# A change to a kernel

A Trainium2 kernel in Tile for eight cores. Each change is traced through the code before it is run; then its result is given, and at the end why.

## The inputs

From the reference program:

~~~python
D_MODEL = 1024
BATCH = 1
SEQ = 1024
DEPTH = 1
HEAD_DIM = 64
N_FOX_HEADS = 8
N_SB_HEADS = 8
FOX_WIDTH = N_FOX_HEADS * HEAD_DIM
SB_WIDTH = N_SB_HEADS * HEAD_DIM
MIX_WIDTH = FOX_WIDTH + SB_WIDTH
IN_COLS = 3 * FOX_WIDTH + 3 * SB_WIDTH + N_FOX_HEADS
Q_BLOCK = 128
N_MEM = 256
N_MEM_HEADS = 4
MEM_HEAD_DIM = D_MODEL // N_MEM_HEADS
D_FF = ((8 * D_MODEL // 3 + 255) // 256) * 256
CONV_WIDTH = 3
EPS = 1e-6
kernel_name = "hybrid_fox_stickbreak_memxattn_convffn"
_drawn_inputs = setup_float32
def setup_float32(seed: int = 0) -> dict:
    key = jax.random.key(0)
    ks = jax.random.split(key, 24)
    f32 = jnp.float32
    def nrm(k, shape, fan_in):
        return jax.random.normal(k, shape, f32) * (fan_in ** -0.5)
    def gain(k, shape):
        return 1.0 + 0.02 * jax.random.normal(k, shape, f32)
    return {
        "x": jax.random.normal(ks[0], (BATCH, SEQ, D_MODEL), f32),
        "mem": jax.random.normal(ks[1], (BATCH, N_MEM, D_MODEL), f32),
        "attn_norm_g": gain(ks[2], (DEPTH, D_MODEL)),
        "w_in": nrm(ks[3], (DEPTH, D_MODEL, IN_COLS), D_MODEL),
        "b_forget": jnp.linspace(1.0, 6.0, N_FOX_HEADS, dtype=f32)[None, :]
                    + 0.1 * jax.random.normal(ks[4], (DEPTH, N_FOX_HEADS), f32),
        "fox_out_g": gain(ks[5], (DEPTH, FOX_WIDTH)),
        "sb_out_g": gain(ks[6], (DEPTH, SB_WIDTH)),
        "w_out": nrm(ks[7], (DEPTH, MIX_WIDTH, D_MODEL), MIX_WIDTH),
        "xattn_norm_g": gain(ks[8], (DEPTH, D_MODEL)),
        "mem_norm_g": gain(ks[9], (DEPTH, D_MODEL)),
        "w_mq": nrm(ks[10], (DEPTH, D_MODEL, D_MODEL), D_MODEL),
        "w_mkv": nrm(ks[11], (DEPTH, D_MODEL, 2 * D_MODEL), D_MODEL),
        "w_mo": nrm(ks[12], (DEPTH, D_MODEL, D_MODEL), D_MODEL),
        "ffn_norm_g": gain(ks[13], (DEPTH, D_MODEL)),
        "w_up": nrm(ks[14], (DEPTH, D_MODEL, 2 * D_FF), D_MODEL),
        "conv_w": nrm(ks[15], (DEPTH, CONV_WIDTH, 2 * D_FF), CONV_WIDTH),
        "conv_b": 0.02 * jax.random.normal(ks[16], (DEPTH, 2 * D_FF), f32),
        "w_down": nrm(ks[17], (DEPTH, D_FF, D_MODEL), D_FF),
        "final_norm_g": gain(ks[18], (D_MODEL,)),
    }
def setup_float32(seed=0):
    import zlib
    import numpy as np
    out = dict(_drawn_inputs(seed))
    spreads = {}
    factors = {'attn_norm_g': 2.669,
     'fox_out_g': 5.226,
     'sb_out_g': 5.088,
     'xattn_norm_g': 8.0,
     'mem_norm_g': 8.0,
     'ffn_norm_g': 4.772,
     'conv_b': 4.984,
     'final_norm_g': 2.903}
    for name, (base, spread) in spreads.items():
        noise = np.random.default_rng([zlib.crc32(name.encode()), seed]).standard_normal(out[name].shape)
        drawn = base * np.exp(spread * noise) if base else spread * noise
        out[name] = __import__('jax').numpy.asarray(drawn.astype(out[name].dtype))
    for name, factor in factors.items():
        out[name] = (out[name] * factor).astype(out[name].dtype)
    return out
def setup_inputs():
    return {k: jnp.asarray(v).astype(jnp.bfloat16) for k, v in setup_float32(0).items()}
~~~

## The kernel

This version passes the check below.

~~~python
import numpy as np
import concourse.bass as bass
import concourse.tile as tile
from concourse import mybir
BF = mybir.dt.bfloat16
F32 = mybir.dt.float32
F16 = mybir.dt.float16
ACT = mybir.ActivationFunctionType
ALU = mybir.AluOpType
AX = mybir.AxisListType
RG = [list(range(8))]
EPS = 1e-6
NEG = -1.0e30
D = 1024
NF = 44
EIGHT = ("core_a", "core_b", "hbm")
HEAD = ("core_a", "core_b")
PLAN = """
~8 cnG xsq0A gaP gaeV xsq1A xep0V xpw0G xjr0V xmm0P xsq2A xep1V xpw1G xc0V xsq3A xep2G xpw2G xjr1V
xjr2V ~4 xmm1P xsq4A xep3V xpw3G xmm2P xc1V xsq5A xep4G xpw4G xjr3V wg0V ~2 xmm3P xc2A xep5G xpw5G
xjr4V wg1G xjr5V xc3A ~2 xmm5P xc5V xsq6A xmm4P q1P xc4V xsq7A xep6G xpw6G wg2G xjr6V xep7V xmm6P
qx1V msqA k1P xc6V qe1A mepV xpw7G mpwG xjr7V xmm7P ke1A ocG mjrV opV xc7A Z5P v3P v2P kp5A ve3A
mmmP sc5V ve2A k0P sb5G wq1P ke0A gnP wqe1A q0P gneA meV v0P qe0A qx0V kv1P ve0A kv0P kve1A fb0P
kve0A Z2P fbe0A Z0P kp2A v6P kp0A sc2V F4P fb1P ve6A Z1P fbe1A v1P sc0V sb2G kp1A v7P ve1A Z3P ve7A
v5P kp3A T2P sc1V sb0G ve5A Z4P aT2A v4P kp4A T5P odP ve4A Z6P odeV kp6A PV2P aT5V ob2A Z7P sb1G
sc4V T0P kp7A tbA wq0P PV5P wqe0V g1A sb4G ob5A aT0A g1vV fa1P sc6V fa0P fae1V sb6G T4P g2P fae0V
aT4A F0P g2eA sc7V sndG g3P T6P g3eA sc3V PV4P sb7G gb1P aT6A ob4A gb0P ge1A sb3G mx4V T7P PV0P ge0A
dm4V S14P ob0V aT7A F1P mx0V ex14A PV7P T1P ob7A aT1A mx1V F2P PV6P ob6A PV1P dm0V F3P dm1V ob1A
mx2V S01P S00P ex01A T3P mx3V ex00A F5P aT3A mx5V F7P PV3P dm2V oxP ob3A dm5V dm3V mx7V S06P oxeA
dm7V S04P ex06A S03P ex04A S07P ex03A S05P ex07A S02P ex05A S15P F6P ex02A O03P mx6V ex15A dm6V O01P
rd03V os03A S16P rd01V os01A S17P ex16A O02P ex17A O00P rd02V os02A rd00V O13P rd13V os00A O11P
os13A rd11V O12P ot0P os11A rd12V O10P oe0A rd10V os10A os12A ot1P oe1A
"""
def input_shard_spec():
    return {
        "b_forget": (None, EIGHT),
        "mem": (None, "hbm", None),
        "w_mq": (None, None, HEAD),
        "w_mo": (None, HEAD, None),
    }
def kernel(tc, ins, outs):
    nc = tc.nc
    out = outs[0]
    pid = nc.partition_id()
    hid = pid // 2
    x = ins["x"][0]
    w_in = ins["w_in"][0]
    mem = ins["mem"][0]
    w_mq = ins["w_mq"][0]
    w_mkv = ins["w_mkv"][0]
    w_mo = ins["w_mo"][0]
    w_out = ins["w_out"][0]
    w_up = ins["w_up"][0]
    w_down = ins["w_down"][0]
    conv_w = ins["conv_w"][0]
    conv_b = ins["conv_b"][:, :]
    from contextlib import ExitStack
    top = ExitStack()
    with top:
        cst = top.enter_context(tc.tile_pool(name="cst", bufs=1))
        sml = top.enter_context(tc.tile_pool(name="sml", bufs=1))
        big = top.enter_context(tc.tile_pool(name="big", bufs=1))
        K = 1024
        WUP_AT = [0, 8, 16, 24, 48, 32, 40, 61, 69]
        WDN_AT = [77, 81, 85, 89, 93, 97, 101, 105, 109, 113, 117]
        gp = nc.gpsimd
        SYNC, NOSYNC = mybir.DependencyClass.Sync, mybir.DependencyClass.NoSync
        def after(inst, others, cls=NOSYNC):
            for o in others:
                tc.add_manual_dep(inst.ins, o.ins.name, mybir.DependencyInfo(cls, mybir.DependencyReason.DATA))
            return inst
        table = {"load": None, "used": []}
        def tables(name):
            ld = nc.scalar.preload_act_table_set(name)
            after(ld, table["used"] + ([table["load"]] if table["load"] else []))
            table["load"], table["used"] = ld, []
        def act(*a, **k):
            i_ = after(nc.scalar.activation(*a, **k), [table["load"]])
            table["used"].append(i_)
            return i_
        tables("sigmoid_and_others")
        bulk = []
        def bulk_load(**k):
            i_ = nc.sync.dma_start(**k)
            if len(bulk) >= 3:
                after(i_, [bulk[-3]], SYNC)
            bulk.append(i_)
        P1 = [[1, 128]]
        def const(name, dt, shape=(128, 128), pool=cst):
            return pool.tile(list(shape), dt, name=name)
        onesh = const("onesh", F16)
        gp.memset(onesh[:], 1.0)
        jh = const("jh", F16)
        gp.affine_select(out=jh[:], in_=onesh[:], pattern=P1, compare_op=ALU.is_equal, fill=0.0,
                         base=-127, channel_multiplier=1)
        identh = const("identh", F16)
        gp.affine_select(out=identh[:], in_=onesh[:], pattern=P1, compare_op=ALU.is_equal, fill=0.0,
                         base=0, channel_multiplier=-1)
        mhalf = const("mhalf", F32, (128, 1))
        nc.vector.memset(mhalf[:], -0.5)
        xown = sml.tile([128, D], BF, name="xown")
        xoT = sml.tile([128, 8, 128], BF, name="xoT")
        presb = sml.tile([128, 128], F32, name="presb")
        wout = big.tile([128, 8, D], BF, name="wout", offset=81 * K)
        a_all = big.tile([128, 8, 8, 128], F16, name="a_all", offset=97 * K)
        b_all = big.tile([128, 8, D], F16, name="b_all", offset=113 * K)
        oT = sml.tile([128, 8, 128], F16, name="oT")
        oTr = sml.tile([128, 8, 128], F16, name="oTr")
        gT = cst.tile([128, 84], F32, name="gT")
        cwT = cst.tile([128, 132], F32, name="cwT")
        gfin = cst.tile([128, D], BF, name="gfin")
        ab = ExitStack()
        pa = ab.enter_context(tc.tile_pool(name="pa", bufs=1))
        wk = ab.enter_context(tc.tile_pool(name="wk", bufs=2))
        psA = ab.enter_context(tc.tile_pool(name="psA", bufs=1, space=bass.MemoryType.PSUM))
        Es = []
        for n in range(2):
            E = pa.tile([128, D + 1], F32, name=f"E{n}")
            nc.vector.memset(E[:, 0:1], 1.0)
            Es.append(E)
        def tr_ps():
            return psA.tile([128, 8, 128], F16, name="trp", tag="tr", bufs=1)
        def mm_ps():
            return psA.tile([128, 512], F32, name="mmp", tag="mm", bufs=3)
        def s_ps():
            return psA.tile([128, D], F32, name="sp", tag="s", bufs=2)
        xs = big.tile([128, 8, D], BF, name="xs", offset=16 * K)
        xT = big.tile([128, 8, D], F16, name="xT", offset=32 * K)
        wi = big.tile([128, 8, 385], BF, name="wi", offset=48 * K)
        wis = big.tile([128, 8, 385], F16, name="wis", offset=54 * K + 64)
        g0 = pa.tile([8, 128], BF, name="g0")
        g1 = pa.tile([76, 128], BF, name="g1")
        g2 = pa.tile([88, 128], BF, name="g2")
        g3 = pa.tile([44, 128], BF, name="g3")
        def rows(ap):
            return ap.flatten().rearrange("(a b) -> a b", b=128)
        def load_x(t):
            nc.sync.dma_start(out=xs[:, t, :], in_=x[t * 128:(t + 1) * 128, :])
        def load_wi(slot, j):
            nc.sync.dma_start(out=wi[:, :, slot * 64:slot * 64 + 64],
                              in_=w_in[:, bass.ds(pid * 64 + 512 * j, 64)].rearrange("(k p) c -> p k c", p=128))
        nc.scalar.dma_start(out=g0[:], in_=rows(ins["attn_norm_g"][:, :]))
        bfg = sml.tile([128, 1], BF, name="bfg")
        nc.scalar.dma_start(out=bfg[:], in_=ins["b_forget"][:, :].broadcast_to([128, 1]))
        for t in range(6):
            load_x(t)
        for slot, j in ((0, 0), (1, 3), (2, 1), (3, 4)):
            load_wi(slot, j)
        for t in range(6, 8):
            load_x(t)
        load_wi(4, 5)
        load_wi(5, 2)
        nc.sync.dma_start(out=wi[:, :, 384:385], in_=w_in[:, bass.ds(pid + 3072, 1)].rearrange("(k p) c -> p k c", p=128))
        ms = pa.tile([128, D], BF, name="ms")
        wq = big.tile([128, 8, 256], BF, name="wq", offset=61 * K)
        wkv = big.tile([128, 8, 2, 256], BF, name="wkv", offset=65 * K)
        wo = big.tile([128, 2, D], BF, name="wo", offset=73 * K)
        nc.sync.dma_start(out=ms[:], in_=mem[:, :])
        nc.sync.dma_start(out=xown[:], in_=x[bass.ds(pid * 128, 128), :])
        for j in range(2):
            nc.sync.dma_start(out=wkv[:, :, j, :],
                              in_=w_mkv[:, bass.ds(hid * 256 + 1024 * j, 256)].rearrange("(k p) c -> p k c", p=128))
        nc.sync.dma_start(out=wq[:], in_=w_mq.rearrange("(k p) c -> p k c", p=128))
        for i, n in enumerate(("xattn_norm_g", "mem_norm_g", "ffn_norm_g")):
            nc.sync.dma_start(out=g1[8 * i:8 * i + 8, :], in_=rows(ins[n][:, :]))
        nc.sync.dma_start(out=g1[24:32, 0:64], in_=ins["fox_out_g"][:, :].flatten().rearrange("(a b) -> a b", b=64))
        nc.sync.dma_start(out=g1[24:32, 64:128], in_=ins["sb_out_g"][:, :].flatten().rearrange("(a b) -> a b", b=64))
        nc.sync.dma_start(out=g1[32:76, :], in_=rows(conv_b))
        cw = rows(conv_w)
        nc.sync.dma_start(out=g2[:], in_=cw[0:88, :])
        nc.sync.dma_start(out=g3[:], in_=cw[88:132, :])
        nc.sync.dma_start(out=wo[:], in_=w_mo.rearrange("(k p) c -> p k c", p=128))
        for h2 in range(2):
            nc.sync.dma_start(out=wout[64 * h2:64 * h2 + 64, :, :],
                              in_=w_out[512 * h2:512 * h2 + 512, :].rearrange("(r p) c -> p r c", p=64))
        nc.sync.dma_start(out=gfin[:], in_=ins["final_norm_g"][:].rearrange("(o d) -> o d", o=1).broadcast_to([128, D]))
        wup = {}
        def load_up(c, pool):
            t_ = pool.tile([128, 8, 2, 256], BF, name=f"wup{c}", **({"offset": WUP_AT[c] * K} if c < 9 else {}))
            for g in range(2):
                bulk_load(out=t_[:, :, g, :],
                          in_=w_up[:, g * 2816 + c * 256:g * 2816 + c * 256 + 256].rearrange("(k p) c -> p k c", p=128))
            wup[c] = t_
        for c in range(2):
            load_up(c, big)
        onesb = const("onesb", BF)
        nc.vector.memset(onesb[:], 1.0)
        onesf = const("onesf", F32)
        nc.vector.memset(onesf[:], 1.0)
        epsx = const("epsx", F32, (128, 1))
        nc.vector.memset(epsx[:], EPS / 1024)
        epsc = const("epsc", F32, (128, 1))
        nc.vector.memset(epsc[:], EPS)
        meanb = const("meanb", BF)
        nc.vector.memset(meanb[:], 1.0 / 1024)
        zb = const("zb", BF)
        nc.vector.memset(zb[:], 0.0)
        mqks = const("mqks", BF)
        mqk = const("mqk", BF)
        mkq = const("mkq", BF)
        cumt = const("cumt", F32)
        identf = const("identf", F32)
        half = const("half", BF)
        hm8 = const("hm8", F32, (128, 8))
        hm = const("hm", F32, (128, 1))
        g_attn = cst.tile([128, 8], F32, name="g_attn")
        ncb = big.tile([128, D], F32, name="ncb", offset=48 * K)
        junk = wk.tile([128, D], BF, name="junk", tag="junk", bufs=1)
        rx = sml.tile([128, 8], F32, name="rx")
        qT = pa.tile([128, 2, D], F16, name="qT")
        nc.vector.memset(qT[64:128, 0, :], 0.0)
        nc.vector.memset(qT[0:64, 1, :], 0.0)
        kT = pa.tile([128, D], F16, name="kT")
        vv = pa.tile([128, 8, 129], F16, name="vv")
        nc.vector.memset(vv[:, :, 128:129], 1.0)
        bf32 = sml.tile([128, 1], F32, name="bf32")
        nc.vector.tensor_copy(bf32[:], bfg[:])
        tt = sml.tile([128, 8], F32, name="tt")
        nlf = sml.tile([128, 8], F32, name="nlf")
        negc = sml.tile([128, 8], F32, name="negc")
        crow = sml.tile([8, 128], F32, name="crow")
        osb = pa.tile([128, 8, 128], F16, name="osb")
        mx = sml.tile([128, 8], F32, name="mx")
        dm = pa.tile([128, 8, 128], BF, name="dm")
        a_s = pa.tile([128, 8, 128], F16, name="a_s")
        b_s = pa.tile([128, D], F16, name="b_s")
        mT = pa.tile([128, 8, 128], F16, name="mT")
        kvT = pa.tile([128, 2, 2, 128], F16, name="kvT")
        wqT = big.tile([128, 2, D], BF, name="wqT", offset=77 * K)
        gx16 = sml.tile([128, 8], F32, name="gx16")
        gm32 = sml.tile([128, 8], F32, name="gm32")
        presi = sml.tile([128, 1], F32, name="presi")
        g_x, g_mem, g_ffn, g_o = (gT[:, 8 * i:8 * i + 8] for i in range(1, 5))
        cbT = gT[:, 40:84]
        st = {}
        steps = {}
        def step(name):
            def put(fn):
                steps[name] = fn
                return fn
            return put
        def copy(e, dst, src):
            if e == "A":
                nc.scalar.copy(dst, src)
            else:
                nc.vector.tensor_copy(dst, src)
        def warm(n):
            du = mm_ps()
            for _ in range(n):
                nc.tensor.matmul(du[:], onesh[:], onesh[:].unsqueeze(1).to_broadcast([128, 4, 128]), start=True, stop=True)
        def norm_steps(p, src, r, diag, inv, ps_name):
            ss = sml.tile([128, 1], F32, name=f"{p}_s")
            se = sml.tile([128, 1], F32, name=f"{p}_e")
            @step(p[0] + "sq" + p[1:])
            def _(e):
                nc.scalar.activation(junk[:], src, ACT.Square, scale=1.0 / 1024, accum_out=ss[:])
            @step(p[0] + "ep" + p[1:])
            def _(e):
                (nc.vector if e == "V" else gp).tensor_scalar_add(se[:], ss[:], EPS / 1024)
            @step(p[0] + "pw" + p[1:])
            def _(e):
                gp.tensor_tensor(r, se[:], mhalf[:], ALU.pow)
            @step(p[0] + "jr" + p[1:])
            def _(e):
                jr = wk.tile([128, 128], F16, name="jr", tag="jr", bufs=3)
                nc.vector.tensor_scalar_mul(jr[:], diag, r)
                st[p, "jr"] = jr
            @step(p[0] + "mm" + p[1:])
            def _(e):
                tp = s_ps()
                for k in range(8):
                    nc.tensor.matmul(tp[:, k * 128:(k + 1) * 128], inv(k), st[p, "jr"][:], start=True, stop=True)
                st[ps_name] = tp
        def x_steps(t):
            i = 7 - t
            norm_steps(f"x{t}", xs[:, t, :], rx[:, t:t + 1], jh[:], lambda k: xs[:, t, k * 128:(k + 1) * 128], f"xp{t}")
            @step(f"xc{t}")
            def _(e):
                copy(e, xT[:, :, i * 128:(i + 1) * 128], st[f"xp{t}"][:].rearrange("p (k q) -> p k q", k=8))
        for t in range(8):
            x_steps(t)
        @step("cn")
        def _(e):
            gp.affine_select(out=mqks[:], in_=zb[:], pattern=P1, compare_op=ALU.is_gt,
                             fill=NEG, base=0, channel_multiplier=-1)
            gp.affine_select(out=cumt[:], in_=onesf[:], pattern=[[-1, 128]], compare_op=ALU.is_ge,
                             fill=0.0, base=0, channel_multiplier=1)
            gp.affine_select(out=mqk[:], in_=zb[:], pattern=P1, compare_op=ALU.is_ge,
                             fill=NEG, base=0, channel_multiplier=-1)
            gp.affine_select(out=mkq[:], in_=zb[:], pattern=[[-1, 128]], compare_op=ALU.is_ge,
                             fill=NEG, base=0, channel_multiplier=1)
            gp.tensor_copy(identf[:], identh[:])
            gp.memset(half[:], 0.0)
            gp.memset(half[0:64, 0:64], 1.0 / 512)
            gp.memset(half[64:128, 64:128], 1.0 / 512)
            gp.memset(hm8[:], 1.0)
            gp.memset(hm8[:, 0:1], 0.0)
            gp.tensor_copy(hm[:], hm8[:, bass.ds(pid, 1)])
        @step("ga")
        def _(e):
            st["ga"] = mm_ps()
            nc.tensor.matmul(st["ga"][:, 0:8], g0[:], identh[0:8, 0:8], start=True, stop=True)
        @step("gae")
        def _(e):
            nc.vector.tensor_scalar_mul(g_attn[:], st["ga"][:, 0:8], 1.0 / 32)
        def w_step(n, lo, hi):
            @step(f"wg{n}")
            def _(e):
                (nc.vector if e == "V" else gp).tensor_tensor(
                    wis[:, :, lo:hi], wi[:, :, lo:hi], g_attn[:].unsqueeze(2).to_broadcast([128, 8, hi - lo]), ALU.mult)
        w_step(0, 0, 128)
        w_step(1, 128, 256)
        w_step(2, 256, 385)
        def qk_steps(h):
            sl = slice(h * 512, h * 512 + 512)
            def proj(n, j):
                @step(f"{n}{h}")
                def _(e):
                    st[n, h] = ps = mm_ps()
                    for k in range(8):
                        nc.tensor.matmul(ps[:], wis[:, k, j * 128:(j + 1) * 128], xT[:, k, sl], start=(k == 0), stop=(k == 7))
            proj("q", 0)
            proj("k", 1)
            def scale_q(n, p):
                @step(f"{n}{h}")
                def _(e):
                    if e == "A":
                        nc.scalar.mul(qT[p, p.start // 64, sl], st["q", h][p, :], 0.125)
                    else:
                        nc.vector.tensor_scalar_mul(qT[p, p.start // 64, sl], st["q", h][p, :], 0.125)
            scale_q("qe", slice(0, 64))
            scale_q("qx", slice(64, 128))
            @step(f"ke{h}")
            def _(e):
                copy(e, kT[:, sl], st["k", h][:])
        qk_steps(1)
        qk_steps(0)
        def scores(i, hd, mask):
            n = D - i * 128
            zp = s_ps()
            for a in range(0, n, 512):
                e = min(n, a + 512)
                nc.tensor.matmul(zp[:, a:e], qT[:, hd, i * 128:(i + 1) * 128], kT[:, i * 128 + a:i * 128 + e],
                                 start=True, stop=(a > 0), skip_group_check=True)
            nc.tensor.matmul(zp[:, 0:128], identh[:], mask[:], start=False, stop=True, skip_group_check=True)
            return zp
        KEEP_AT = {0: 16, 1: 20, 2: 24, 3: 27.5}
        turn = []
        def attn_steps(i):
            n = D - i * 128
            nb = 8 - i
            @step(f"v{i}")
            def _(e):
                st["v", i] = ps = mm_ps()
                for k in range(8):
                    nc.tensor.matmul(ps[:, 0:129], xT[:, k, i * 128:(i + 1) * 128], wis[:, k, 256:385], start=(k == 0), stop=(k == 7))
            @step(f"ve{i}")
            def _(e):
                ps = st["v", i]
                nc.scalar.activation(tt[:, 7 - i:8 - i], ps[:, 128:129], ACT.Identity, bias=bf32[:])
                nc.scalar.copy(vv[:, i, 0:128], ps[:, 0:128])
            @step(f"Z{i}")
            def _(e):
                st["Z", i] = scores(i, 1, mqks)
            @step(f"kp{i}")
            def _(e):
                if i in KEEP_AT:
                    keep = big.tile([128, n], F32, name=f"keep{i}", offset=int(KEEP_AT[i] * K))
                else:
                    keep = pa.tile([128, n], F32, name=f"keep{i}")
                act(keep[:], st["Z", i][:, 0:n], ACT.Sigmoid, scale=-1.0)
                st["keep", i] = keep
            @step(f"sc{i}")
            def _(e):
                E = Es[len(turn) % 2]
                turn.append(i)
                st["E", i] = E
                keep = st["keep", i]
                nc.vector.tensor_tensor_scan(E[:, 1:n + 1], keep[:], keep[:], 1.0, ALU.mult, ALU.bypass)
            @step(f"sb{i}")
            def _(e):
                E = st["E", i]
                a_ = pa.tile([128, n], F16, name=f"a_{i}")
                for a in range(0, n, 512):
                    b = min(n, a + 512)
                    gp.tensor_tensor(a_[:, a:b], E[:, a:b], E[:, a + 1:b + 1], ALU.subtract)
                st["a", i] = a_
            @step(f"T{i}")
            def _(e):
                st["T", i] = tp = tr_ps()
                for j in range(nb):
                    nc.tensor.transpose(tp[:, j, :], st["a", i][:, j * 128:(j + 1) * 128], identh[:])
            @step(f"aT{i}")
            def _(e):
                st["aT", i] = aT = wk.tile([128, 8, 128], F16, name="aT", tag="aT")
                copy(e, aT[:, 0:nb, :], st["T", i][:, 0:nb, :])
            @step(f"PV{i}")
            def _(e):
                st["PV", i] = op = mm_ps()
                for j in range(nb):
                    nc.tensor.matmul(op[:, 0:64], st["aT", i][:, j, :], vv[:, i + j, 0:64], start=(j == 0), stop=(j == nb - 1))
            @step(f"ob{i}")
            def _(e):
                copy(e, osb[:, i, 64:128], st["PV", i][:, 0:64])
            @step(f"F{i}")
            def _(e):
                st["F", i] = scores(i, 0, mqk)
            @step(f"mx{i}")
            def _(e):
                nc.vector.tensor_tensor_reduce(junk[:, 0:n], st["F", i][:, 0:n], ncb[:, i * 128:D], 1.0, -3.0e38, ALU.add, ALU.max,
                                               mx[:, i:i + 1])
            @step(f"dm{i}")
            def _(e):
                nc.vector.tensor_scalar(dm[:, i, :], identh[:], mx[:, i:i + 1], -1.0, ALU.mult, ALU.mult)
        for i in range(8):
            attn_steps(i)
        @step("tb")
        def _(e):
            tables("natural_log_exp_and_others")
        @step("g1")
        def _(e):
            for n in ("ab", "ex", "ln"):
                st[n] = sml.tile([128, 8], F32, name=f"g_{n}")
            nc.scalar.activation(st["ab"][:], tt[:], ACT.Abs)
            act(st["ex"][:], st["ab"][:], ACT.Exp, scale=-1.0)
            act(st["ln"][:], st["ex"][:], ACT.Ln, bias=1.0)
        @step("g1v")
        def _(e):
            mn = sml.tile([128, 8], F32, name="g_mn")
            nc.vector.tensor_scalar_min(mn[:], tt[:], 0.0)
            nc.vector.tensor_tensor(nlf[:], st["ln"][:], mn[:], ALU.subtract)
        @step("g2")
        def _(e):
            st["g2"] = cps = mm_ps()
            nc.tensor.matmul(cps[:, 0:8], cumt[:], nlf[:], start=True, stop=False, skip_group_check=True)
            for t in range(7):
                nc.tensor.matmul(cps[:, t + 1:8], onesf[:], nlf[:, t:t + 1].to_broadcast([128, 7 - t]), start=False,
                                 stop=(t == 6), skip_group_check=True)
        @step("g2e")
        def _(e):
            nc.scalar.copy(negc[:], st["g2"][:, 0:8])
        @step("g3")
        def _(e):
            st["g3"] = rps = mm_ps()
            nc.tensor.matmul(rps[0:8, 0:128], negc[:], identf[:], start=True, stop=True)
        @step("g3e")
        def _(e):
            nc.scalar.copy(crow[:], st["g3"][0:8, 0:128])
        def row_steps(h):
            @step(f"gb{h}")
            def _(e):
                st["gb", h] = bps = mm_ps()
                for q_ in range(4):
                    t = 7 - (h * 4 + q_)
                    nc.tensor.matmul(bps[:, q_ * 128:(q_ + 1) * 128], identf[0:8, t:t + 1].to_broadcast([8, 128]), crow[:],
                                     start=True, stop=True)
            @step(f"ge{h}")
            def _(e):
                copy(e, ncb[:, h * 512:h * 512 + 512], st["gb", h][:])
        def fox_steps(h):
            base = h * 4
            row_steps(h)
            def prob(j):
                nq = min(4, j - base + 1)
                @step(f"S{h}{j}")
                def _(e):
                    st["S", h, j] = sp = mm_ps()
                    nc.tensor.matmul(sp[:, 0:nq * 128], kT[:, j * 128:(j + 1) * 128],
                                     qT[:, 0, base * 128:(base + nq) * 128], start=True, stop=False, skip_group_check=True)
                    nc.tensor.matmul(sp[:, 0:nq * 128], onesb[:], dm[:, base:base + nq, :], start=False,
                                     stop=(j - base >= 4), skip_group_check=True)
                    if j - base < 4:
                        q_ = j - base
                        nc.tensor.matmul(sp[:, q_ * 128:(q_ + 1) * 128], identh[:], mkq[:], start=False, stop=True,
                                         skip_group_check=True)
                @step(f"ex{h}{j}")
                def _(e):
                    st["pt", h, j] = pt = wk.tile([128, nq * 128], F16, name=f"pt{h}{j}", bufs=1)
                    act(pt[:], st["S", h, j][:, 0:nq * 128], ACT.Exp, bias=negc[:, 7 - j:8 - j])
            for j in range(base, 8):
                prob(j)
            def outp(q_):
                i = base + q_
                @step(f"O{h}{q_}")
                def _(e):
                    st["O", i] = op = mm_ps()
                    for j in range(i, 8):
                        nc.tensor.matmul(op[:, 0:65], st["pt", h, j][:, q_ * 128:(q_ + 1) * 128], vv[:, j, 64:129],
                                         start=(j == i), stop=(j == 7))
                @step(f"rd{h}{q_}")
                def _(e):
                    st["rd", i] = rd = wk.tile([128, 1], F32, name="rd", tag="rd")
                    nc.vector.reciprocal(rd[:], st["O", i][:, 64:65])
                @step(f"os{h}{q_}")
                def _(e):
                    nc.scalar.activation(osb[:, i, 0:64], st["O", i][:, 0:64], ACT.Copy, scale=st["rd", i][:])
            for q_ in range(4):
                outp(q_)
            @step(f"ot{h}")
            def _(e):
                st["ot", h] = tp = tr_ps()
                for i in range(base, base + 4):
                    nc.tensor.transpose(tp[:, 7 - i, :], osb[:, i, :], jh[:])
            @step(f"oe{h}")
            def _(e):
                s_ = slice(4 * (1 - h), 4 * (1 - h) + 4)
                copy(e, oT[:, s_, :], st["ot", h][:, s_, :])
        fox_steps(0)
        fox_steps(1)
        @step("gn")
        def _(e):
            st["gn"] = gps = mm_ps()
            nc.tensor.matmul(gps[:, 0:76], g1[:], identh[0:76, 0:76], start=True, stop=True)
            nc.tensor.matmul(gps[:, 128:216], g2[:], identh[0:88, 0:88], start=True, stop=True)
            nc.tensor.matmul(gps[:, 256:300], g3[:], identh[0:44, 0:44], start=True, stop=True)
        @step("gne")
        def _(e):
            gps = st["gn"]
            nc.scalar.copy(gT[:, 8:84], gps[:, 0:76])
            nc.scalar.copy(cwT[:, 0:88], gps[:, 128:216])
            nc.scalar.copy(cwT[:, 88:132], gps[:, 256:300])
        rmem = sml.tile([128, 1], F32, name="rmem")
        norm_steps("m", ms[:], rmem[:], identh[:], lambda k: ms[:, k * 128:(k + 1) * 128], "mp")
        @step("me")
        def _(e):
            nc.vector.tensor_scalar_mul(gm32[:], g_mem, 1.0 / 32)
            nc.vector.tensor_scalar_mul(gx16[:], g_x, 1.0 / 16)
            nc.vector.tensor_tensor(mT[:], st["mp"][:].rearrange("p (k q) -> p k q", k=8),
                                    gm32[:].unsqueeze(2).to_broadcast([128, 8, 128]), ALU.mult)
        def fold_steps(j):
            @step(f"kv{j}")
            def _(e):
                st["kv", j] = ps = mm_ps()
                for c in range(2):
                    for k in range(8):
                        nc.tensor.matmul(ps[:, c * 128:(c + 1) * 128], wkv[:, k, j, c * 128:(c + 1) * 128], mT[:, k, :],
                                         start=(k == 0), stop=(k == 7))
            @step(f"kve{j}")
            def _(e):
                copy(e, kvT[:, j, :, :], st["kv", j][:, 0:256])
            @step(f"wq{j}")
            def _(e):
                st["wq", j] = tp = s_ps()
                for k in range(8):
                    nc.tensor.matmul(tp[:, k * 128:(k + 1) * 128], wq[:, k, j * 128:(j + 1) * 128], identh[:], start=True, stop=True)
            @step(f"wqe{j}")
            def _(e):
                copy(e, wqT[:, j, :], st["wq", j][:])
            @step(f"fa{j}")
            def _(e):
                st["fa", j] = ps = mm_ps()
                for k4 in range(4):
                    k = j * 4 + k4
                    for c in range(2):
                        nc.tensor.matmul(ps[:, k4 * 128:(k4 + 1) * 128], wqT[:, c, k * 128:(k + 1) * 128], kvT[:, 0, c, :],
                                         start=(c == 0), stop=(c == 1))
            @step(f"fae{j}")
            def _(e):
                nc.vector.tensor_tensor(a_s[:, j * 4:j * 4 + 4, :], st["fa", j][:].rearrange("p (k m) -> p k m", k=4),
                                        gx16[:, j * 4:j * 4 + 4].unsqueeze(2).to_broadcast([128, 4, 128]), ALU.mult)
            @step(f"fb{j}")
            def _(e):
                st["fb", j] = ps = mm_ps()
                for c in range(2):
                    nc.tensor.matmul(ps[:], kvT[:, 1, c, :], wo[:, c, j * 512:j * 512 + 512], start=(c == 0), stop=(c == 1))
            @step(f"fbe{j}")
            def _(e):
                copy(e, b_s[:, j * 512:j * 512 + 512], st["fb", j][:])
        fold_steps(0)
        fold_steps(1)
        @step("snd")
        def _(e):
            with tc.collective(replica_groups=RG, shared_outs=[a_all[:], b_all[:]], sems=2) as cc:
                i0 = cc.remote_dma_broadcast_einops(a_all[:], a_s[:], remote_sem=cc.sems[0], repeat="R p k m -> S p R k m")
                i1 = cc.remote_dma_broadcast_einops(b_all[:], b_s[:], remote_sem=cc.sems[1], repeat="R p f -> S p R f")
                cc.wait_inc(cc.sems[0], i0, acquire=[a_all[:]])
                cc.wait_inc(cc.sems[1], i1, acquire=[b_all[:]])
        @step("oc")
        def _(e):
            st["ro"] = ro_ = sml.tile([128, 1], F32, name="ro_")
            gp.tensor_copy(ro_[:], rx[:, bass.ds(pid, 1)])
        @step("op")
        def _(e):
            pres = sml.tile([128, 1], F32, name="pres")
            nc.vector.tensor_scalar(pres[:], st["ro"][:], 1.0 / 32, 1.0, ALU.mult, ALU.min)
            nc.vector.reciprocal(presi[:], pres[:])
            st["dg"] = dg = wk.tile([128, 128], F32, name="dg", tag="dg", bufs=1)
            nc.vector.tensor_scalar_mul(dg[:], identf[:], pres[:])
        @step("od")
        def _(e):
            st["od"] = ps = mm_ps()
            nc.tensor.matmul(ps[:, 0:128], onesf[:], st["dg"][:], start=True, stop=True)
        @step("ode")
        def _(e):
            nc.vector.tensor_copy(presb[:], st["od"][:, 0:128])
        @step("ox")
        def _(e):
            st["ox"] = tp = s_ps()
            for k in range(8):
                nc.tensor.matmul(tp[:, k * 128:(k + 1) * 128], xown[:, k * 128:(k + 1) * 128], identh[:], start=True, stop=True)
        @step("oxe")
        def _(e):
            copy(e, xoT[:], st["ox"][:].rearrange("p (k q) -> p k q", k=8))
        with tc.manual_schedule(engines={mybir.EngineType.PE, mybir.EngineType.Activation, mybir.EngineType.DVE,
                                         mybir.EngineType.Pool}):
            for token in PLAN.split():
                if token[0] == "~":
                    warm(int(token[1:]))
                else:
                    steps[token[:-1]](token[-1])
            with tc.collective(replica_groups=RG, shared_outs=[oTr[:]], sems=1) as cc:
                i0 = cc.remote_dma_broadcast_einops(oTr[:], oT[:], remote_sem=cc.sems[0], rearrange="R p S f -> S p R f")
                cc.wait_inc(cc.sems[0], i0, acquire=[oTr[:]])
        ab.close()
        wk = top.enter_context(tc.tile_pool(name="wk2", bufs=2))
        pc = top.enter_context(tc.tile_pool(name="pc", bufs=1, reuse_waits="tile"))
        for c in range(2, 9):
            load_up(c, big)
        for c in range(9, 11):
            load_up(c, pc)
        x1T = pc.tile([128, 8, 128], F32, name="x1T")
        x2T = pc.tile([128, 8, 128], F32, name="x2T")
        h3T = pc.tile([128, 8, 130], F16, name="h3T")
        mixT = pc.tile([128, 8, 128], F16, name="mixT")
        h2T = pc.tile([128, 8, 128], F16, name="h2T")
        hsnd = pc.tile([128, 16], F16, name="hsnd")
        hrcv = pc.tile([128, 8, 16], F16, name="hrcv")
        cx = ExitStack()
        psC = cx.enter_context(tc.tile_pool(name="psC", bufs=1, space=bass.MemoryType.PSUM))
        def half_ps():
            return psC.tile([128, 4, 128], F32, name="hp", tag="h", bufs=4)
        def stat_ps():
            return psC.tile([128, 128], F32, name="st", tag="st", bufs=2)
        def rstd_act(ps, n, name):
            l_ = wk.tile([128, n], F32, name=name + "_l")
            r_ = wk.tile([128, n], F32, name=name + "_r")
            act(l_[:], ps, ACT.Ln, bias=epsc[:])
            act(r_[:], l_[:], ACT.Exp, scale=-0.5)
            return r_
        H4 = (slice(0, 4), slice(4, 8))
        sq = wk.tile([128, 8, 128], BF, name="sq", tag="sq", bufs=2)
        st = stat_ps()
        for h in H4:
            nc.scalar.activation(sq[:, h, :], oTr[:, h, :], ACT.Square)
        for r_ in range(8):
            nc.tensor.matmul(st[:], half[:], sq[:, r_, :], start=(r_ == 0), stop=(r_ == 7))
        oTg = wk.tile([128, 8, 128], F32, name="oTg", tag="f4", bufs=2)
        nc.vector.tensor_tensor(oTg[:], oTr[:], g_o.unsqueeze(2).to_broadcast([128, 8, 128]), ALU.mult)
        ro = rstd_act(st[:], 128, "ro")
        for h in H4:
            nc.vector.tensor_tensor(mixT[:, h, :], oTg[:, h, :], ro[:].unsqueeze(1).to_broadcast([128, 4, 128]), ALU.mult)
        sq1 = wk.tile([128, 8, 128], BF, name="sq1", tag="sq", bufs=2)
        st1 = stat_ps()
        for n, h in enumerate(H4):
            ps = half_ps()
            for c in range(4):
                for r_ in range(8):
                    nc.tensor.matmul(ps[:, c, :], wout[:, r_, (4 * n + c) * 128:(4 * n + c + 1) * 128], mixT[:, r_, :],
                                     start=(r_ == 0), stop=(r_ == 7))
            nc.vector.tensor_tensor(x1T[:, h, :], ps[:], xoT[:, h, :], ALU.add)
            nc.vector.tensor_tensor(h2T[:, h, :], x1T[:, h, :], presb[:].unsqueeze(1).to_broadcast([128, 4, 128]), ALU.mult)
            nc.scalar.activation(sq1[:, h, :], x1T[:, h, :], ACT.Square)
        for k in range(8):
            nc.tensor.matmul(st1[:, 0:1], sq1[:, k, :], meanb[:, 0:1], start=(k == 0), stop=(k == 7))
        r1 = rstd_act(st1[:, 0:1], 1, "r1")
        scl = sml.tile([128, 1], F32, name="scl")
        nscl = sml.tile([128, 1], F32, name="nscl")
        nc.vector.tensor_tensor(scl[:], r1[:], presi[:], ALU.mult)
        nc.vector.tensor_scalar_mul(nscl[:], scl[:], -1.0)
        lps = [psC.tile([128, 512], F32, name="lp", tag="h", bufs=4) for _ in range(2)]
        for n in range(2):
            for hf in range(2):
                for k in range(4 * n, 4 * n + 4):
                    nc.tensor.matmul(lps[hf][:], h2T[:, k, :], a_all[:, 4 * hf:4 * hf + 4, k, :], start=(k == 0), stop=(k == 7))
        pn = wk.tile([128, 8, 128], F16, name="pn", tag="pn", bufs=1)
        mx4 = sml.tile([128, 4], F32, name="mx4")
        nm4 = sml.tile([128, 4], F32, name="nm4")
        den = sml.tile([128, 4], F32, name="den")
        rden = sml.tile([128, 4], F32, name="rden")
        pe = wk.tile([128, 4, 256], F16, name="pe", tag="pe", bufs=1)
        pT = wk.tile([128, 8, 128], F16, name="pT", tag="pT", bufs=1)
        tp = psC.tile([128, 8, 128], F16, name="tp2", tag="t", bufs=1)
        for hf in range(2):
            h2 = slice(2 * hf, 2 * hf + 2)
            nc.vector.tensor_reduce(mx4[:, h2], lps[hf][:].rearrange("p (h m) -> p h m", h=2), AX.X, ALU.max)
            nc.vector.tensor_scalar_mul(nm4[:, h2], mx4[:, h2], nscl[:])
            for h in range(2):
                g = 2 * hf + h
                act(pe[:, g, :], lps[hf][:, h * 256:h * 256 + 256], ACT.Exp, bias=nm4[:, g:g + 1],
                                     scale=scl[:], accum_out=den[:, g:g + 1])
            nc.vector.reciprocal(rden[:, h2], den[:, h2])
            for h in range(2):
                g = 2 * hf + h
                nc.vector.tensor_scalar_mul(pn[:, 2 * g:2 * g + 2, :], pe[:, g, :].rearrange("p (a m) -> p a m", a=2), rden[:, g:g + 1])
            for k in range(4 * hf, 4 * hf + 4):
                nc.tensor.transpose(tp[:, k, :], pn[:, k, :], identh[:])
            nc.vector.tensor_copy(pT[:, H4[hf], :], tp[:, H4[hf], :])
        sq2 = wk.tile([128, 8, 128], BF, name="sq2", tag="sq", bufs=2)
        st2 = stat_ps()
        for n, h in enumerate(H4):
            ps = half_ps()
            for c in range(4):
                for k in range(8):
                    nc.tensor.matmul(ps[:, c, :], b_all[:, k, (4 * n + c) * 128:(4 * n + c + 1) * 128], pT[:, k, :],
                                     start=(k == 0), stop=(k == 7))
            nc.vector.tensor_tensor(x2T[:, h, :], ps[:], x1T[:, h, :], ALU.add)
            nc.scalar.activation(sq2[:, h, :], x2T[:, h, :], ACT.Square)
        for k in range(8):
            nc.tensor.matmul(st2[:], meanb[:], sq2[:, k, :], start=(k == 0), stop=(k == 7))
        x2g = wk.tile([128, 8, 128], F32, name="x2g", tag="f4", bufs=2)
        nc.vector.tensor_tensor(x2g[:], x2T[:], g_ffn.unsqueeze(2).to_broadcast([128, 8, 128]), ALU.mult)
        r2 = rstd_act(st2[:], 128, "r2")
        nc.vector.tensor_tensor(hsnd[:].rearrange("p (k q) -> p k q", k=8), x2g[:, :, 126:128],
                                r2[:, 126:128].unsqueeze(1).to_broadcast([128, 8, 2]), ALU.mult)
        with tc.collective(replica_groups=RG, shared_outs=[hrcv[:]], sems=1) as cc:
            i0 = cc.remote_dma_broadcast_einops(hrcv[:], hsnd[:], remote_sem=cc.sems[0], repeat="R p f -> S p R f")
            cc.wait_inc(cc.sems[0], i0, acquire=[hrcv[:]])
        for h in H4:
            nc.vector.tensor_tensor(h3T[:, h, 2:130], x2g[:, h, :], r2[:].unsqueeze(1).to_broadcast([128, 4, 128]), ALU.mult)
        nc.vector.tensor_scalar_mul(h3T[:, :, 0:2], hrcv[:].rearrange("p s f -> p (s f)")[:, bass.ds((pid + 7) % 8 * 16, 16)]
                                    .rearrange("p (k q) -> p k q", k=8), hm[:])
        cx.close()
        wdn = []
        for c in range(11):
            t_ = big.tile([128, 2, D], BF, name=f"wdn{c}", offset=WDN_AT[c] * K)
            bulk_load(out=t_[:], in_=w_down[c * 256:(c + 1) * 256, :].rearrange("(j p) c -> p j c", p=128))
            wdn.append(t_)
        tables("silu_and_others")
        fx = ExitStack()
        psF = fx.enter_context(tc.tile_pool(name="psF", bufs=1, space=bass.MemoryType.PSUM))
        d0 = psF.tile([128, 512], F32, name="d0", tag="d0")
        d1 = psF.tile([128, 512], F32, name="d1", tag="d1")
        for k in range(8):
            dd = (d0, d1)[k // 4]
            nc.tensor.matmul(dd[:, k % 4 * 128:k % 4 * 128 + 128], x2T[:, k, :], identf[:], start=(k % 4 == 0), stop=False,
                             skip_group_check=True)
        def up_main(j, lo):
            u = psF.tile([128, 130], F32, name="u", tag="u", bufs=6)
            g, jj = divmod(j, 22)
            w = wup[jj // 2]
            for k in range(8):
                nc.tensor.matmul(u[:, lo:130], w[:, k, g, jj % 2 * 128:jj % 2 * 128 + 128], h3T[:, k, lo:130],
                                 start=(k == 0), stop=(k == 7))
            return u
        def up_halo(j, u):
            g, jj = divmod(j, 22)
            w = wup[jj // 2]
            for k in range(8):
                nc.tensor.matmul(u[:, 0:2], w[:, k, g, jj % 2 * 128:jj % 2 * 128 + 128], h3T[:, k, 0:2],
                                 start=(k == 0), stop=(k == 7))
        def conv(j, u):
            y0 = wk.tile([128, 128], F32, name="y0", tag="y0", bufs=3)
            nc.scalar.activation(y0[:], u[:, 2:130], ACT.Identity, bias=cbT[:, j:j + 1], scale=cwT[:, 88 + j:89 + j])
            y1 = wk.tile([128, 128], F32, name="y1", tag="y1", bufs=3)
            nc.vector.scalar_tensor_tensor(y1[:], u[:, 1:129], cwT[:, 44 + j:45 + j], y0[:], ALU.mult, ALU.add)
            y2 = wk.tile([128, 128], BF, name="y2", tag="y2", bufs=4)
            nc.vector.scalar_tensor_tensor(y2[:], u[:, 0:128], cwT[:, j:j + 1], y1[:], ALU.mult, ALU.add)
            return y2
        def down(j, act):
            for hf, dd in enumerate((d0, d1)):
                nc.tensor.matmul(dd[:], act[:], wdn[j // 2][:, j % 2, hf * 512:hf * 512 + 512], start=False, stop=(j == 21),
                                 skip_group_check=True)
        pend = []
        us = {}
        EARLY = 3
        for j in range(EARLY):
            for jj in (j, j + 22):
                us[jj] = up_main(jj, 2)
        for j in range(22):
            ys = []
            for jj in (j, j + 22):
                if j < EARLY:
                    up_halo(jj, us[jj])
                else:
                    us[jj] = up_main(jj, 0)
                ys.append(conv(jj, us[jj]))
            sg = wk.tile([128, 128], BF, name="sg", tag="sg")
            act(sg[:], ys[0][:], ACT.Silu)
            gv = wk.tile([128, 128], BF, name="gv", tag="gv", bufs=4)
            nc.gpsimd.tensor_tensor(gv[:], sg[:], ys[1][:], ALU.mult)
            pend.append((j, gv))
            if len(pend) > 2:
                down(*pend.pop(0))
        while pend:
            down(*pend.pop(0))
        y = pc.tile([128, D], BF, name="y")
        junk2 = wk.tile([128, 512], BF, name="junk2", tag="junk2", bufs=1)
        ss3 = sml.tile([128, 2], F32, name="ss3")
        for hf, dd in enumerate((d0, d1)):
            nc.scalar.activation(junk2[:], dd[:], ACT.Square, scale=1.0 / 32, accum_out=ss3[:, hf:hf + 1])
        v3 = sml.tile([128, 1], F32, name="v3")
        nc.vector.scalar_tensor_tensor(v3[:], ss3[:, 0:1], EPS, ss3[:, 1:2], ALU.add, ALU.add)
        r3 = sml.tile([128, 1], F32, name="r3")
        nc.gpsimd.tensor_tensor(r3[:], v3[:], mhalf[:], ALU.pow)
        for hf, dd in enumerate((d0, d1)):
            s_ = slice(hf * 512, hf * 512 + 512)
            nc.vector.scalar_tensor_tensor(y[:, s_], dd[:], r3[:], gfin[:, s_], ALU.mult, ALU.mult)
        yall = big.tile([128, 8, D], BF, name="yall", offset=0)
        with tc.collective(replica_groups=RG, shared_outs=[yall[:]], sems=1) as cc:
            i0 = cc.remote_dma_broadcast_einops(yall[:], y[:], remote_sem=cc.sems[0], repeat="R p f -> S p R f")
            cc.wait_inc(cc.sems[0], i0, acquire=[yall[:]])
        for r_ in range(8):
            nc.sync.dma_start(out=out[0, r_ * 128:(r_ + 1) * 128, :], in_=yall[:, r_, :])
        fx.close()
~~~

## The check

Each version is built for the chip and then run in the instruction-level simulator with its race detector on. The run must end, and the outputs must be finite and agree with the reference within bounds. A version can fail by a data race, a semaphore race, a deadlock, NaN or inf, wrong values, a read of memory that it has not written, or a refusal by the build. The simulator fills memory that was never written with NaN and refuses most reads of bytes that still belong to an earlier tile. Tile gives a tile its slot at its first write; tiles of one tag take their slots in the order in which the code first writes them, while other ready work may be reordered; a deadlock over slots is found when the kernel is built. The race detector takes semaphore waits and drains, with what follows from them, as order. Queue order serves between TensorE's matmuls and transposes, except in the row-tile case below; on another engine it does not order a compute instruction's write after an earlier compute instruction's read, whatever the distance. It also counts as data races, when nothing orders them, two engines on one PSUM bank and 32-partition quadrant, reads included; two matmuls from different row tiles of one tiling mode into one bank and quadrant; and two Pool instructions in which different Q7 cores both read or both write the same 16 partitions, the cores being counted from each operand's start partition. A wait on an engine's compute instruction covers its earlier compute instructions. Most reads of SBUF or PSUM bytes last written under another tensor's name are refused, padding included.

## Change 1, to the kernel above

~~~diff
--- before.py
+++ after.py
@@ -2,6 +2,12 @@
 import concourse.bass as bass
 import concourse.tile as tile
 from concourse import mybir
+from concourse.libnrt import (
+    TRN2_NUM_CORES_PER_NODE,
+    PhysicalAddress,
+    get_dma_mask_from_physical,
+    logical_to_physical_core_id,
+)
 BF = mybir.dt.bfloat16
 F32 = mybir.dt.float32
 F16 = mybir.dt.float16
@@ -31,6 +37,17 @@
 rd03V os03A S16P rd01V os01A S17P ex16A O02P ex17A O00P rd02V os02A rd00V O13P rd13V os00A O11P
 os13A rd11V O12P ot0P os11A rd12V O10P oe0A rd10V os10A os12A ot1P oe1A
 """
+def routes(node):
+    n = TRN2_NUM_CORES_PER_NODE
+    phys = [logical_to_physical_core_id(lg, node, trn_type="TRN2") for lg in range(n)]
+    out = {}
+    for lg, ps in enumerate(phys):
+        pd = phys[lg - lg % 8]
+        mask = get_dma_mask_from_physical(ps, pd)
+        mine = [e for e in range(16) if mask >> e & 1][:8]
+        assert len(mine) == 8 and pd // 8 == ps // 8
+        out[ps] = (lg % 8, pd, sum(1 << e for e in mine))
+    return out
 def input_shard_spec():
     return {
         "b_forget": (None, EIGHT),
@@ -796,9 +813,17 @@
             s_ = slice(hf * 512, hf * 512 + 512)
             nc.vector.scalar_tensor_tensor(y[:, s_], dd[:], r3[:], gfin[:, s_], ALU.mult, ALU.mult)
         yall = big.tile([128, 8, D], BF, name="yall", offset=0)
+        n_core = TRN2_NUM_CORES_PER_NODE
+        same = routes(0) == routes(1)
         with tc.collective(replica_groups=RG, shared_outs=[yall[:]], sems=1) as cc:
-            i0 = cc.remote_dma_broadcast_einops(yall[:], y[:], remote_sem=cc.sems[0], repeat="R p f -> S p R f")
-            cc.wait_inc(cc.sems[0], i0, acquire=[yall[:]])
+            for arm in tc.SwitchCoreId([mybir.EngineType.Pool], n=n_core if same else 4 * n_core):
+                rank, dst, mask = routes(arm.node_id_4 & 1)[arm.pa.phys]
+                pa_ = PhysicalAddress.from_phys(dst)
+                cc.remote_dma_fused([bass.RemoteDMATransfer(
+                    dma_engine_mask=mask, srcs=[y[:]],
+                    dsts=[bass.Dst(yall[:, rank, :], rid=pa_.rid, pnc=pa_.pnc, write_sem=cc.sems[0].sem)])])
+                if rank == 0:
+                    cc.wait_inc(cc.sems[0], 64, acquire=[yall[:]])
         for r_ in range(8):
             nc.sync.dma_start(out=out[0, r_ * 128:(r_ + 1) * 128, :], in_=yall[:, r_, :])
         fx.close()
~~~

### Trace

1. The hunks in order.
   - The import hunk adds four names from `concourse.libnrt`; it touches no buffer.
   - `routes(node)` is plain Python. It returns, per physical core, `(lg % 8, pd, mask)`.
   - The tail hunk replaces the broadcast of `y` and its wait. A Pool `SwitchCoreId` now has each core send `y[:]` to `yall[:, rank, :]` on the core `dst`, and `cc.wait_inc(cc.sems[0], 64, acquire=[yall[:]])` stands only under `if rank == 0`. The eight stores `out=out[0, r_ * 128:(r_ + 1) * 128, :], in_=yall[:, r_, :]` are unchanged.
   - Buffers touched are `y`, `yall` (big, offset 0, 8 x 1024 x 2 = 16 KiB per partition) and one collective semaphore. No PSUM bank or pool tag changes.

2. `routes` by hand.
   - For lg = 0, `pd = phys[0]`, so core 0 sends to itself with rank 0.
   - For lg = 3, `pd = phys[3 - 3] = phys[0]`, rank 3. For lg = 7, `pd = phys[0]`, rank 7. For lg = 8 the target moves to `phys[8]`, the next chip.
   - The target of a group of eight is therefore always the logical rank-0 core. No entry ever has a rank 1 to 7 core as `dst`.
   - The mask keeps the first eight set bits, and the assert requires eight of them and the same chip. The values from `get_dma_mask_from_physical` are not printed.

3. Do the shapes and memories agree?
   - `srcs=[y[:]]` is [128, 1024] bf16, and `yall[:, rank, :]` is [128, 1024] bf16. Both are SBUF, and partitions come from dim 0.
   - At rank 7 the destination runs from byte 14336 to 16384, the end of the tile.
   - The eight destinations are disjoint slices, so no two senders write the same bytes. Shape and bounds are in order.

4. Is 64 the right count?
   - Each sender names eight engines. If each participating engine posts one increment, eight senders give 8 x 8 = 64 on rank 0's semaphore.
   - The Trainium skill's DMA page says that a DMA's semaphore counts its participating engines, each landing after that engine's data, and that only the full count means all data has landed.
   - A wait for all 64 covers all eight senders together, so partial counts from mixed senders cannot satisfy it. How `remote_dma_fused` counts its increments is not printed, but 64 fits the mask of eight.

5. Is `y` complete before the send?
   - `y` is written in two halves by VectorE `scalar_tensor_tensor(y[:, s_], ...)`, and `srcs=[y[:]]` names the whole tile inside the traced arm. Tile derives the read-after-write from the tile access.
   - Nothing writes `y` afterwards, so a send still in flight cannot be overtaken by a local write.

6. Are rank 0's bytes free when the peers write?
   - `yall` at offset 0 spans 0 to 16 KiB. `WUP_AT = [0, 8, 16, ...]` puts `wup0` at 0 to 8 KiB and `wup1` at 8 to 16 KiB.
   - Those tiles are read by `up_main` and `up_halo` for j up to 3 and for j + 22. Every core's `y` depends on its own matmuls only, so a fast peer could be early.
   - `shared_outs=[yall[:]]` is kept, which declares the destination to the collective as in the earlier collectives of this kernel. The ready-signal mechanism is not printed; its declaration is unchanged by the diff.

7. Is `yall` written on every core that reads it?
   - The reads are `nc.sync.dma_start(out=out[0, r_ * 128:(r_ + 1) * 128, :], in_=yall[:, r_, :])` for r_ = 0 to 7. They stand outside the `for arm` loop and outside `if rank == 0`, so all eight cores issue all eight.
   - Core 0: slices 0 to 7 are written by the eight sends, and the wait with `acquire` precedes the stores.
   - Core 3: its only action in the switch is to send `y` to core 0. By step 2 no core's `dst` is core 3. Its stores for r_ = 0, 3 and 7 read bytes 0 to 2047, 6144 to 8191 and 14336 to 16383 of each partition.
   - Core 7 is the same. Before the change, `repeat="R p f -> S p R f"` delivered `y` to every core, and every core waited.
   - No local instruction writes `yall` either; the name occurs only in the tile call, the collective and the stores.

8. What do those bytes hold on cores 1 to 7?
   - Bytes 0 to 8191 were last written by the loads of `wup0`, bytes 8192 to 16383 by the loads of `wup1`: `load_up(c, big)` for c in 0 and 1. Nothing else printed is placed at offsets below 16 KiB; `xs` starts at 16 KiB and `KEEP_AT[0]` is 16.
   - The first store of core 1, r_ = 0, reads `yall[:, 0, :]`, whose bytes were last written under the name `wup0`. The check refuses most reads of bytes last written under another tensor's name.
   - The refusal does not depend on timing, because no write to these bytes under `yall` exists on cores 1 to 7 on any schedule.

9. Could the declaration make the read harmless?
   - `shared_outs` names a destination; it moves no data. `acquire=[yall[:]]` sits only in the rank 0 arm, so the other cores do not execute it.
   - If the simulator's bookkeeping nonetheless treated `yall` as owned on every core, the stores there would carry stale weights into `out`. Whether the check compares only core 0's output is not printed; in that case alone the run could end well. That leaves an escape.

10. Neighbours and waits.
   - Pool's instruction before the switch is the `pow` for `r3`, already consumed by VectorE before `y` exists.
   - The removed `cc.wait_inc(cc.sems[0], i0, ...)` was the wait on all cores. On cores 1 to 7 the sync queue has nothing remote to wait for, so no deadlock arises; the stores simply run. On core 0 the 64 is reachable since all eight cores send.

11. Forecast. Routing, shapes and count agree, and rank 0 looks correct. The fault met first is the unguarded output stores on cores 1 to 7, which read `yall` bytes last written as `wup0` and `wup1`; it is certain by the code's data flow. Wrong values rank behind it, were the read let through. A pass remains possible if reads by the other cores are neither tracked nor compared. The expected result is a refused stale read.

Verdict before the run: it reads memory that it has not written, or goes out of bounds (chance of passing: 30 in 100).

### Result

The version read memory that it had not written, or went out of bounds.

~~~text
concourse.bass_interp.WorkerFailure: Worker process crashed during simulation: 8 (exit code 1)
Worker 8 raised RuntimeError: Attempt to read data for sbuf tensor yall_2296 (id: 382) accessed memory that's potentially conflicting with
- wup0_190 (line 196, id: 36)
~~~

## Trying a fix

Steps 7 and 8 found this fault: worker 8 is refused a read of `yall_2296` (id 382) over `wup0_190` (line 196, id 36), the weights at offset 0. The stores belong behind rank 0's wait, on Pool, the only engine named in `SwitchCoreId`.

~~~diff
--- before.py
+++ after.py
@@ -825,5 +825,4 @@
                 if rank == 0:
                     cc.wait_inc(cc.sems[0], 64, acquire=[yall[:]])
-        for r_ in range(8):
-            nc.sync.dma_start(out=out[0, r_ * 128:(r_ + 1) * 128, :], in_=yall[:, r_, :])
+                    gp.dma_start(out=out[0].rearrange("(r p) c -> p r c", p=128), in_=yall[:])
         fx.close()
~~~

Only the rank 0 arm now reads `yall`, and that read waits for its count of 64, so all eight slices have landed. The single store covers the same 8 x 128 rows. Cores 1 to 7 leave `out` unwritten, which fails if the check compares their outputs too. A local store inside an arm of the collective may also be refused by the build. The first risk weighs most, yet gathering on rank 0 suggests that its output is the one compared. Chance of passing: 72 in 100.

The patched version passed the check.

The run confirms that a read of `yall` confined to the rank 0 arm is accepted, that such a store may stand in an arm of the collective, and that seven cores may leave `out` unwritten; it was not run on a chip. The patch cures the fault because cores 1 to 7 no longer read `yall`, not because the store now stands behind rank 0's wait: in change 1 the stores after the join already waited for 64. It gives up the Sync queue and the eight separate stores for one Pool store. Merging them was not tested apart from the move.

## Why change 1 failed

The rule comes from the check: most reads of bytes last written under another tensor's name are refused. Before the change, `repeat="R p f -> S p R f"` filled `yall` on every core, and the acquire made the stores wait for that data. The patched version keeps the store to the core that received the slices.

On a chip (not run) those stores would move `w_up` weights into `out`. Whether that `out` is shared or ever used is not printed, so harm is unclear.

The trace in hindsight. The forecast was right, by the true cause. Steps 7 and 8 decided it.

Step 10 is false where it says "the sync queue has nothing remote to wait for" and "the stores simply run". The arms announce different totals, so stores after the join wait for the largest, 64, which the join pads on the other arms; they wait, then read bytes that nothing wrote under `yall`. Step 9's "the other cores do not execute it" misleads in the same way: `cc.wait_inc` as called here executes nothing on any core, and its acquire orders these later stores too, so step 11's "unguarded output stores" is wrong as well: they were ordered but had no data. The absence of deadlock stands. Step 6 is false in "Every core's `y` depends on its own matmuls only": `y` also rests on what the peers sent in the earlier collectives, `hrcv` last. After that exchange a fast peer can still be early, as the step says.

Step 9's doubt is settled: reads on other cores are tracked. Steps 4 and 6 rested on unprinted counting and ready signals; the pass of the patched version supports both in the simulator.

To carry over. When a broadcast to all cores becomes a gather to one core, check each later read of the destination on the cores that no longer receive: a wait declared in one arm orders reads but supplies no data elsewhere.
